# A change to a kernel

A Trainium2 kernel in Tile. Each change is traced through the code before it is run; then its result is given, and at the end why.

## The inputs

From the reference program:

~~~python
D_MODEL = 1024
BATCH = 1
SEQ = 4096
DEPTH = 1
D_HYENA = 768
D_LRU = 768
D_MIX = D_HYENA + D_LRU
N_HYENA_GROUPS = 12
N_LRU_HEADS = 12
LRU_HEAD_DIM = D_LRU // N_LRU_HEADS
D_IN = 4 * D_HYENA + 2 * D_LRU
HYENA_SHORT_CONV = 3
LRU_CONV = 4
FILTER_EMB_DIM = 33
FILTER_BANDS = (FILTER_EMB_DIM - 1) // 2
FILTER_HIDDEN = 64
FILTER_TARGET = 1e-2
FAST_DECAY_PCT = 0.3
SLOW_DECAY_PCT = 1.5
MIN_DECAY = math.log(FILTER_TARGET) / FAST_DECAY_PCT
MAX_DECAY = math.log(FILTER_TARGET) / SLOW_DECAY_PCT
LRU_C = 8.0
EPS = 1e-6
kernel_name = "hymba_hyena_rglru_bidir_block"
_drawn_inputs = setup_inputs
def setup_inputs(seed: int = 0) -> dict:
    key = jax.random.key(seed)
    ks = iter(jax.random.split(key, 40))
    f32 = jnp.float32
    def nrm(shape, scale):
        return jax.random.normal(next(ks), shape, f32) * scale
    x = jax.random.normal(next(ks), (BATCH, SEQ, D_MODEL), f32)
    a_c = jax.random.uniform(next(ks), (DEPTH, 2, D_LRU), f32, 0.9, 0.999)
    a_base = a_c ** (1.0 / LRU_C)
    lru_lam = jnp.log(a_base) - jnp.log1p(-a_base)
    return {
        "x": x,
        "norm_g": 1.0 + nrm((DEPTH, D_MODEL), 0.02),
        "w_in": nrm((DEPTH, D_MODEL, D_IN), D_MODEL ** -0.5),
        "hy_conv_w": nrm((DEPTH, HYENA_SHORT_CONV, 3 * D_HYENA), HYENA_SHORT_CONV ** -0.5),
        "hy_conv_b": nrm((DEPTH, 3 * D_HYENA), 0.02),
        "flt_w1": nrm((DEPTH, FILTER_EMB_DIM, FILTER_HIDDEN), FILTER_EMB_DIM ** -0.5),
        "flt_b1": nrm((DEPTH, FILTER_HIDDEN), 0.02),
        "flt_f1": 1.0 + nrm((DEPTH, FILTER_HIDDEN), 0.02),
        "flt_w2": nrm((DEPTH, FILTER_HIDDEN, FILTER_HIDDEN), FILTER_HIDDEN ** -0.5),
        "flt_b2": nrm((DEPTH, FILTER_HIDDEN), 0.02),
        "flt_f2": 1.0 + nrm((DEPTH, FILTER_HIDDEN), 0.02),
        "flt_w3": nrm((DEPTH, FILTER_HIDDEN, FILTER_HIDDEN), FILTER_HIDDEN ** -0.5),
        "flt_b3": nrm((DEPTH, FILTER_HIDDEN), 0.02),
        "flt_f3": 1.0 + nrm((DEPTH, FILTER_HIDDEN), 0.02),
        "flt_w4": nrm((DEPTH, FILTER_HIDDEN, 2 * D_HYENA), FILTER_HIDDEN ** -0.5),
        "hy_skip": nrm((DEPTH, D_HYENA), 0.5),
        "lru_conv_w": nrm((DEPTH, LRU_CONV, D_LRU), LRU_CONV ** -0.5),
        "lru_conv_b": nrm((DEPTH, D_LRU), 0.02),
        "lru_wa": nrm((DEPTH, 2, N_LRU_HEADS, LRU_HEAD_DIM, LRU_HEAD_DIM), LRU_HEAD_DIM ** -0.5),
        "lru_ba": nrm((DEPTH, 2, D_LRU), 0.02),
        "lru_wx": nrm((DEPTH, 2, N_LRU_HEADS, LRU_HEAD_DIM, LRU_HEAD_DIM), LRU_HEAD_DIM ** -0.5),
        "lru_bx": nrm((DEPTH, 2, D_LRU), 0.02),
        "lru_lam": lru_lam,
        "hy_out_g": 1.0 + nrm((DEPTH, D_HYENA), 0.02),
        "lru_out_g": 1.0 + nrm((DEPTH, D_LRU), 0.02),
        "w_out": nrm((DEPTH, D_MIX, D_MODEL), D_MIX ** -0.5),
        "final_g": 1.0 + nrm((D_MODEL,), 0.02),
    }
def setup_inputs(seed=0):
    import zlib
    import numpy as np
    out = dict(_drawn_inputs(seed))
    spreads = {}
    factors = {'norm_g': 3.19,
     'hy_conv_b': 4.44,
     'flt_b1': 8.0,
     'flt_f1': 8.0,
     'flt_b2': 8.0,
     'flt_f2': 8.0,
     'flt_b3': 8.0,
     'flt_f3': 64.0,
     'lru_ba': 25.488,
     'lru_bx': 23.331,
     'hy_out_g': 35.928,
     'lru_out_g': 33.237,
     'final_g': 7.85}
    for name, (base, spread) in spreads.items():
        noise = np.random.default_rng([zlib.crc32(name.encode()), seed]).standard_normal(out[name].shape)
        drawn = base * np.exp(spread * noise) if base else spread * noise
        out[name] = __import__('jax').numpy.asarray(drawn.astype(out[name].dtype))
    for name, factor in factors.items():
        out[name] = (out[name] * factor).astype(out[name].dtype)
    return out
~~~

## The kernel

This version passes the check below.

~~~python
import itertools
import math
from contextlib import ExitStack
import numpy as np
import concourse.bass as bass
import concourse.tile as tile
from concourse import mybir
from concourse.masks import make_identity
from concourse._compat import with_exitstack
F32 = mybir.dt.float32
F32R = mybir.dt.float32r
AF = mybir.ActivationFunctionType
ALU = mybir.AluOpType
PSUM = bass.MemoryType.PSUM
DRAM = bass.MemoryType.DRAM
P = 128
L = 4096
D = 1024
C = 768
CB = C // P
KT = D // P
TC = 512
NCH = L // TC
NX = 12
S3 = 0.85
AHEAD = 3
EPS = 1e-6
TWO_PI = 2.0 * math.pi
CW1 = 6.28125
CW2 = float(np.float32(np.floor((TWO_PI - CW1) * 2.0 ** 22) / 2.0 ** 22))
CW3 = float(np.float32(TWO_PI - CW1 - CW2))
MAGIC = 1.5 * 2.0 ** 23
PI_LO = 3.1415925
def shape_constants():
    f = np.float32
    t = np.linspace(0.0, 1.0, L, dtype=f)
    w = f(2.0 * math.pi / L) * np.arange(L, dtype=f)
    bands = np.linspace(1e-4, 15, 16, dtype=f)
    ang = (w[:, None] * bands[None, :]).astype(f).astype(np.float64)
    z = np.concatenate([t[:, None], np.cos(ang), -np.sin(ang)], 1).astype(f)
    zf = np.zeros((P, L), f)
    zf[:33] = z.T
    zf[64:97, 1:] = z[:0:-1].T
    tn = np.zeros((P, 64), f)
    tn[:64] = -t.reshape(64, 64)
    trev = np.ones(L, f)
    trev[1:] = t[:0:-1]
    tn[64:] = -trev.reshape(64, 64)
    lo, hi = math.log(1e-2) / 0.3, math.log(1e-2) / 1.5
    absd = np.abs(np.linspace(lo, hi, C, dtype=f))[None, :]
    pp = np.arange(128)[:, None].astype(np.float64)
    k1 = np.arange(64)[None, :].astype(np.float64)
    fa = np.zeros((128, 128))
    fa[:, :64] = np.cos(TWO_PI * pp * k1 / 128)
    fa[:, 64:] = -np.sin(TWO_PI * pp * k1 / 128)
    fa[:, 64] = np.cos(math.pi * pp[:, 0])
    j = np.arange(64)
    tb = np.zeros((128, 65, 128))
    ib = np.zeros((128, 65, 128))
    for k in range(65):
        th = TWO_PI * ((j[:, None] * (k + 128 * j[None, :])) % 8192) / 8192
        c, s = np.cos(th), np.sin(th)
        if k == 0 or k == 64:
            r = 0 if k == 0 else 64
            tb[r:r + 64, k, :64] = c
            tb[r:r + 64, k, 64:] = -s
        else:
            tb[:64, k, :64] = c
            tb[:64, k, 64:] = -s
            tb[64:, k, :64] = s
            tb[64:, k, 64:] = c
        wre = np.concatenate([c.T, s.T], 1)
        wim = np.concatenate([-s.T, c.T], 1)
        if k == 0:
            wre[:, 64:] = 0
            wim[:, 64:] = 0
        if k == 64:
            wre = np.concatenate([np.zeros((64, 64)), c.T], 1)
            wim = np.concatenate([np.zeros((64, 64)), -s.T], 1)
        ib[:64, k], ib[64:, k] = wre, wim
    p64 = np.arange(64)[None, :].astype(np.float64)
    kk = np.arange(64)[:, None].astype(np.float64)
    fi = np.zeros((128, 64))
    fi[:64] = 2 * np.cos(TWO_PI * kk * p64 / 128) / 8192
    fi[0] = 1.0 / 8192
    fi[64:] = -2 * np.sin(TWO_PI * kk * p64 / 128) / 8192
    fi[64] = np.cos(math.pi * p64[0]) / 8192
    return dict(c_zf=zf, c_tn=tn, c_absd=absd.astype(f), c_fa=fa.astype(f), c_tb=tb.astype(f),
                c_ib=ib.astype(f), c_fi=fi.astype(f))
@with_exitstack
def tile_hymba_block(ctx: ExitStack, tc: tile.TileContext, a: dict, out: bass.AP, dbg=None):
    nc = tc.nc
    dram = ctx.enter_context(tc.tile_pool(name="dram", bufs=1, space=DRAM))
    cst = ctx.enter_context(tc.tile_pool(name="cst", bufs=1))
    xs = [[dram.tile([P, 2, TC], F32, name=f"xs{n}_{kt}") for kt in range(KT)] for n in range(NCH)]
    xb_d = [dram.tile([P, L], F32, name=f"xbd{b}") for b in range(CB)]
    ut_d = dram.tile([L, C], F32, name="utd")
    x0_d = [dram.tile([P, L], F32, name=f"x0d{b}") for b in range(CB)]
    y_d = [[dram.tile([P, L], F32, name=f"yd{r}_{b}") for b in range(CB)] for r in range(2)]
    yf_d = [dram.tile([P, L], F32, name=f"yfd{b}") for b in range(CB)]
    s_d = [dram.tile([2, CB, P, TC], F32, name=f"sd{n}") for n in range(NCH)]
    ef_d = dram.tile([2, 64, 64, C], F32, name="efd")
    eu_d = dram.tile([2, 64, 64, C], F32, name="eud")
    ey_d = dram.tile([2, 64, 64, C], F32, name="eyd")
    ident = cst.tile([P, P], F32, name="ident")
    make_identity(nc, ident)
    ones = cst.tile([P, 1], F32, name="ones")
    nc.vector.memset(ones, 1.0)
    epsb = cst.tile([P, 1], F32, name="epsb")
    nc.vector.memset(epsb, EPS)
    rn = cst.tile([P, CB], F32, name="rn")
    main = ctx.enter_context(tc.tile_pool(name="main", bufs=1))
    psctx = ExitStack()
    pcfg = dict(pool=psctx.enter_context(tc.tile_pool(name="psa", bufs=1, space=PSUM)), mm=3, aux=2)
    right = ExitStack()
    xpool = right.enter_context(tc.tile_pool(name="xpool", bufs=1, side="right"))
    NW = 10
    def mm_ps():
        return pcfg["pool"].tile([P, TC], F32, name="mm", bufs=pcfg["mm"])
    def aux_ps():
        return pcfg["pool"].tile([P, 2, 512], F32, name="aux", bufs=pcfg["aux"])
    blocks = lambda ap: ap.rearrange("(b c) -> b c", c=P)
    rows2 = lambda ap: ap.rearrange("d (b c) -> (d b) c", c=P)
    groups = [
        [("ng", blocks(a["norm_g"][0]), 8), ("lcw", rows2(a["lru_conv_w"][0]), 24), ("lcb", blocks(a["lru_conv_b"][0]), 6),
         ("hcw", rows2(a["hy_conv_w"][0]), 54), ("hcb", blocks(a["hy_conv_b"][0]), 18)],
        [("ba", rows2(a["lru_ba"][0]), 12), ("bx", rows2(a["lru_bx"][0]), 12), ("lam", rows2(a["lru_lam"][0]), 12),
         ("hog", blocks(a["hy_out_g"][0]), 6), ("log", blocks(a["lru_out_g"][0]), 6)]
        + [(n, a["flt_" + n], 1) for n in ("b1", "f1", "b2", "f2", "b3", "f3")],
    ]
    par = {}
    def load_params(gi, eng):
        rows = cst.tile([P, P], F32, name="rows", bufs=2)
        nc.vector.memset(rows, 0.0)
        cols = cst.tile([P, P], F32, name=f"cols{gi}")
        r0 = 0
        for name, src, n in groups[gi]:
            w = src.shape[-1]
            for q in range(0, P, w):
                eng.dma_start(rows[r0:r0 + n, q:q + w], src)
            par[name] = (cols, r0)
            r0 += n
        ps = aux_ps()[:, 0, 0:P]
        nc.tensor.transpose(ps, rows, ident)
        nc.vector.tensor_copy(cols, ps)
    def prm(name, i):
        t, c0 = par[name]
        return t[:, c0 + i:c0 + i + 1]
    half_b = cst.tile([P, 24], F32, name="half_b")
    sp4 = cst.tile([P, 12], F32, name="sp4")
    nsp4 = cst.tile([P, 12], F32, name="nsp4")
    fb = cst.tile([P, 3], F32, name="fb")
    def derived_params():
        nc.vector.tensor_scalar(half_b, par["ba"][0][:, 0:24], 0.5, None, op0=ALU.mult)
        for li in range(3):
            nc.vector.tensor_tensor(fb[:, li:li + 1], prm(f"b{li + 1}", 0), prm(f"f{li + 1}", 0), ALU.mult)
        t = lambda n: cst.tile([P, 12], F32, name="sp_" + n)
        lam = par["lam"][0][:, par["lam"][1]:par["lam"][1] + 12]
        e = t("e")
        nc.scalar.activation(e, lam, AF.Abs)
        nc.scalar.activation(e, e, AF.Exp, scale=-1.0)
        s = t("s")
        nc.vector.tensor_scalar(s, e, 2.0, None, op0=ALU.add)
        nc.vector.reciprocal(s, s)
        nc.vector.tensor_tensor(s, e, s, ALU.mult)
        s2 = t("s2")
        nc.vector.tensor_tensor(s2, s, s, ALU.mult)
        acc = t("acc")
        nc.vector.memset(acc, 1.0 / 17)
        for k in range(15, 0, -2):
            nc.vector.tensor_tensor(acc, acc, s2, ALU.mult)
            nc.vector.tensor_scalar(acc, acc, 1.0 / k, None, op0=ALU.add)
        nc.vector.tensor_tensor(acc, acc, s, ALU.mult)
        nc.vector.tensor_scalar(e, lam, -1.0, 0.0, op0=ALU.mult, op1=ALU.max)
        nc.vector.scalar_tensor_tensor(acc, acc, 2.0, e, op0=ALU.mult, op1=ALU.add)
        nc.vector.tensor_scalar(sp4, acc, 4.0, None, op0=ALU.mult)
        nc.vector.tensor_scalar(nsp4, acc, -4.0, None, op0=ALU.mult)
    halo = cst.tile([P, 24, 3], F32, name="halo")
    nc.gpsimd.memset(halo, 0.0)
    def phase_x():
        tiles = []
        with tc.tile_pool(name="xp", bufs=1, side="right") as xp:
            for n in range(NCH):
                xt = [xp.tile([P, D], F32, name="xt", bufs=4) for _ in range(4)]
                ss = xp.tile([P, 4], F32, name="ss", bufs=2)
                for q in range(4):
                    t0 = n * TC + q * P
                    nc.sync.dma_start(xt[q], a["x"][0, t0:t0 + P, :])
                    sq = xp.tile([P, D], mybir.dt.bfloat16, name="sq", bufs=1)
                    nc.scalar.activation(sq, xt[q], AF.Square, accum_out=ss[:, q:q + 1])
                rt = xp.tile([P, 4], F32, name="rt", bufs=2)
                nc.scalar.activation(rt, ss, AF.Sqrt, bias=epsb, scale=1.0 / D)
                nc.vector.reciprocal(rt, rt)
                for q in range(4):
                    nc.vector.tensor_scalar(xt[q], xt[q], rt[:, q:q + 1], None, op0=ALU.mult)
                chunk = []
                for kt in range(0, KT, 2):
                    ps = aux_ps()
                    for h in range(2):
                        for q in range(4):
                            nc.tensor.transpose(ps[:, h, q * P:(q + 1) * P], xt[q][:, (kt + h) * P:(kt + h + 1) * P], ident)
                    for h in range(2):
                        g = prm("ng", kt + h)
                        x = xpool.tile([P, 2, TC], F32R, name="x", bufs=NX)
                        nc.scalar.activation(x[:, 0], ps[:, h], AF.Copy, scale=g)
                        nc.vector.scalar_tensor_tensor(x[:, 1], ps[:, h], g, x[:, 0].bitcast(F32),
                                                       op0=ALU.mult, op1=ALU.subtract)
                        nc.sync.dma_start(xs[n][kt + h], x.bitcast(F32))
                        chunk.append(x)
                yield n, chunk
    def load_x(n):
        chunk = []
        for kt in range(KT):
            x = xpool.tile([P, 2, TC], F32R, name="x", bufs=NX)
            nc.sync.dma_start(x.bitcast(F32), xs[n][kt])
            chunk.append(x)
        return chunk
    def load_w(e):
        stg = xpool.tile([P, KT, P], F32, name="s4", bufs=2)
        nc.sync.dma_start(stg, a["w_in"][0][:, e * P:(e + 1) * P].rearrange("(k p) e -> p k e", p=P))
        w = main.tile([P, 2, KT, P], F32R, name="w", bufs=NW)
        nc.vector.tensor_copy(w[:, 0], stg)
        nc.vector.tensor_tensor(w[:, 1], stg, w[:, 0].bitcast(F32), ALU.subtract)
        return w
    def inproj(es, chunks=None):
        get = lambda n: load_x(n) if chunks is None else next(chunks)[1]
        nxt = get(0)
        wt = {e: load_w(e) for e in es}
        for n in range(NCH):
            x = nxt
            for i, e in enumerate(es):
                if i == AHEAD and n + 1 < NCH:
                    nxt = get(n + 1)
                w = wt[e]
                ps = mm_ps()
                for kt in range(KT):
                    nc.tensor.matmul(ps, lhsT=w[:, 0, kt, :], rhs=x[kt][:, 0], start=kt == 0, stop=False)
                    nc.tensor.matmul(ps, lhsT=w[:, 0, kt, :], rhs=x[kt][:, 1], start=False, stop=False)
                    nc.tensor.matmul(ps, lhsT=w[:, 1, kt, :], rhs=x[kt][:, 0], start=False, stop=kt == KT - 1)
                consume(n, e, ps)
                yield
        if chunks is not None:
            for _ in chunks:
                pass
    def conv(n, hi, ps, w, b):
        K = len(w)
        last = n == NCH - 1
        R = xpool.tile([P, TC + 8], F32, name="raw", bufs=2)
        nc.gpsimd.tensor_copy(R[:, 0:K - 1], halo[:, hi, 0:K - 1])
        nc.scalar.activation(R[:, K - 1:K - 1 + TC], ps, AF.Copy)
        if last:
            nc.gpsimd.memset(R[:, K - 1 + TC:TC + 2 * K - 3], 0.0)
        else:
            nc.gpsimd.tensor_copy(halo[:, hi, 0:K - 1], R[:, TC:TC + K - 1])
        skip = K - 2 if n == 0 else 0
        N = TC + (K - 2 if last else 0)
        y = xpool.tile([P, TC + 8], F32, name="cv", bufs=3)
        nc.scalar.activation(y[:, :N], R[:, 0:N], AF.Identity, scale=w[0], bias=b)
        for k in range(1, K):
            nc.vector.scalar_tensor_tensor(y[:, :N], R[:, k:k + N], w[k], y[:, :N], op0=ALU.mult, op1=ALU.add)
        return y, skip, N, n * TC - (K - 2)
    def store_conv(res, dst):
        y, skip, N, t0 = res
        nc.sync.dma_start(dst[:, t0 + skip:t0 + N], y[:, skip:N])
    hold = {}
    def store_u(b, res):
        y, skip, N, t0 = res
        dst = ut_d[:, b * P:(b + 1) * P]
        ps = pcfg["pool"].tile([P, 4, P], F32, name="tp", bufs=1)
        for q in range(4):
            nc.tensor.transpose(ps[:, q, :], y[:, q * P:(q + 1) * P], ident)
        th = xpool.tile([P, 4, P], F32, name="ut", bufs=2)
        nc.scalar.activation(th, ps, AF.Copy)
        if skip:
            nc.sync.dma_start(dst[0:P - 1], th[1:, 0, :])
            nc.sync.dma_start(dst[P - 1:4 * P - 1].rearrange("(q t) c -> t q c", t=P), th[:, 1:, :])
        else:
            nc.sync.dma_start(dst[t0:t0 + TC].rearrange("(q t) c -> t q c", t=P), th)
        if N > TC:
            ps = pcfg["pool"].tile([P, 4, P], F32, name="tp", bufs=1)
            nc.tensor.transpose(ps[0:1, 0, :], y[:, TC:TC + 1], ident)
            th = xpool.tile([P, 4, P], F32, name="ut", bufs=2)
            nc.scalar.activation(th[0:1, 0], ps[0:1, 0], AF.Copy)
            nc.sync.dma_start(dst[L - 1:L], th[0:1, 0])
    def consume(n, e, ps):
        if 24 <= e < 30:
            i = e - 24
            store_conv(conv(n, 18 + i, ps, [prm("lcw", 6 * k + i) for k in range(4)], prm("lcb", i)), xb_d[i])
        elif e < 18:
            r = conv(n, e, ps, [prm("hcw", 18 * k + e) for k in range(3)], prm("hcb", e))
            if e < 6:
                hold[e] = r
            elif e < 12:
                store_conv(r, x0_d[e - 6])
            else:
                y, N = r[0], r[2]
                nc.vector.tensor_tensor(y[:, :N], y[:, :N], hold.pop(e - 12)[0][:, :N], ALU.mult)
                store_u(e - 12, r)
        else:
            g = xpool.tile([P, TC + 8], F32, name="cv", bufs=3)
            nc.scalar.activation(g[:, :TC], ps, AF.Silu)
            r, i = (0, e - 18) if e < 24 else (1, e - 30)
            nc.sync.dma_start(s_d[n][r, i], g[:, :TC])
    def phase_lru():
        T = 1024
        NT = L // T
        with tc.tile_pool(name="lru", bufs=1) as lp:
            for b in range(CB):
                wg = lp.tile([P, 4, P], F32, name="wg")
                nc.gpsimd.memset(wg, 0.0)
                for d in range(2):
                    for gi, nm in enumerate(("lru_wa", "lru_wx")):
                        for hh in range(2):
                            nc.sync.dma_start(wg[64 * hh:64 * hh + 64, 2 * d + gi, 64 * hh:64 * hh + 64],
                                              a[nm][0, d, 2 * b + hh])
                for d in range(2):
                    c = d * CB + b
                    col = lambda t: t[:, c:c + 1]
                    order = list(range(NT)) if d == 0 else list(range(NT - 1, -1, -1))
                    prev = None
                    for pair in (order[0:2], order[2:4]):
                        part = []
                        for n in pair:
                            sl = slice(n * T, (n + 1) * T)
                            xb = lp.tile([P, T], F32, name="xb", bufs=2)
                            nc.sync.dma_start(xb, xb_d[b][:, sl])
                            aa = lp.tile([P, T], F32, name="aa", bufs=3)
                            bb = lp.tile([P, T], F32, name="bb", bufs=3)
                            th = lp.tile([P, T], F32, name="th", bufs=2)
                            m2 = lp.tile([P, T], F32, name="m2", bufs=2)
                            for gi, t in enumerate((th, bb)):
                                ps = aux_ps()
                                for h in range(2):
                                    nc.tensor.matmul(ps[:, h], lhsT=wg[:, 2 * d + gi, :], rhs=xb[:, h * 512:(h + 1) * 512],
                                                     start=True, stop=True)
                                nc.scalar.activation(t, ps.rearrange("p h t -> p (h t)"), AF.Tanh, scale=0.5,
                                                     bias=half_b[:, 12 * gi + c:12 * gi + c + 1])
                            nc.scalar.activation(aa, th, AF.Exp, scale=col(nsp4), bias=col(nsp4))
                            nc.scalar.activation(th, th, AF.Tanh, scale=col(sp4), bias=col(sp4))
                            nc.vector.tensor_tensor(m2, aa, aa, ALU.mult)
                            nc.vector.scalar_tensor_tensor(m2, m2, 1.0, th, op0=ALU.add, op1=ALU.mult)
                            nc.vector.scalar_tensor_tensor(bb, bb, 1.0, xb, op0=ALU.add, op1=ALU.mult)
                            part.append((n, sl, aa, bb, m2))
                            yield
                        for _, _, _, _, m2 in part:
                            nc.scalar.activation(m2, m2, AF.Sqrt, scale=0.25)
                        for n, sl, aa, bb, m2 in part:
                            if n == order[0]:
                                f = 0 if d == 0 else T - 1
                                nc.vector.memset(m2[:, f:f + 1], 0.5)
                            nc.vector.tensor_tensor(bb, bb, m2, ALU.mult)
                            if d == 0:
                                ini = 0.0 if prev is None else prev[:, T - 1:T]
                                nc.vector.tensor_tensor_scan(bb, aa, bb, ini, op0=ALU.mult, op1=ALU.add)
                                nc.sync.dma_start(yf_d[b][:, sl], bb)
                            else:
                                hf = lp.tile([P, T], F32, name="hf", bufs=1)
                                nc.sync.dma_start(hf, yf_d[b][:, sl])
                                ini = 0.0 if prev is None else prev[:, 0:1]
                                nc.vector.tensor_tensor_scan(bb[:, ::-1], aa[:, ::-1], bb[:, ::-1], ini,
                                                             op0=ALU.mult, op1=ALU.add)
                                nc.vector.tensor_tensor(hf, hf, bb, ALU.add)
                                nc.sync.dma_start(y_d[1][b][:, sl], hf)
                            prev = bb
                        yield
    NH = 384
    def hv(t):
        return t[:, :, 0:NH]
    def cv2(t):
        return t.rearrange("p (h c) -> p h c", h=2)
    def phase_filter():
        with ExitStack() as st:
            hid = []
            for i in range(2):
                t = main.tile([P, 2, KT, P], F32R, name="w", bufs=NW).bitcast(F32).rearrange("p a b c -> p (a b c)")
                nc.sync.dma_start(t, a["c_zf"][:, i * 2048:(i + 1) * 2048])
                hid.append(t)
            yield
            with tc.tile_pool(name="flm", bufs=1) as fm:
                T = 1024
                for li, (nm, kk_) in enumerate((("w1", 33), ("w2", 64), ("w3", 64))):
                    wb = fm.tile([P, P], F32, name="b" + nm)
                    nc.vector.memset(wb, 0.0)
                    nc.sync.dma_start(wb[0:kk_, 0:64], a["flt_" + nm][0])
                    nc.sync.dma_start(wb[64:64 + kk_, 64:], a["flt_" + nm][0])
                    for n in range(L // T):
                        hc = hid[n // 2][:, n % 2 * T:(n % 2 + 1) * T]
                        ps = aux_ps()
                        for q in range(2):
                            nc.tensor.matmul(ps[:, q], lhsT=wb, rhs=hc[:, q * 512:(q + 1) * 512], start=True, stop=True)
                        ar = fm.tile([P, T], F32, name="ar", bufs=2)
                        nc.scalar.activation(ar, ps.rearrange("p h t -> p (h t)"), AF.Identity, scale=prm(f"f{li + 1}", 0),
                                             bias=fb[:, li:li + 1])
                        kk = fm.tile([P, T], F32, name="kk", bufs=2)
                        nc.vector.tensor_scalar(kk, ar, 1.0 / TWO_PI, MAGIC, op0=ALU.mult, op1=ALU.add)
                        nc.vector.tensor_scalar(kk, kk, MAGIC, None, op0=ALU.subtract)
                        for cw in (CW1, CW2, CW3):
                            nc.vector.scalar_tensor_tensor(ar, kk, -cw, ar, op0=ALU.mult, op1=ALU.add)
                        nc.vector.tensor_scalar(ar, ar, PI_LO, -PI_LO, op0=ALU.min, op1=ALU.max)
                        nc.scalar.activation(hc, ar, AF.Sin)
                        yield
                nc.vector.memset(hid[0][64:, 0:1], 0.0)
            fw = st.enter_context(tc.tile_pool(name="flt", bufs=1))
            w4 = fw.tile([P, C], F32, name="w4")
            nc.sync.dma_start(w4[0:64, :], a["flt_w4"][0, :, 0:C])
            nc.sync.dma_start(w4[64:, :], a["flt_w4"][0, :, C:2 * C])
            absd = fw.tile([P, C], F32, name="absd")
            nc.sync.dma_start(absd, a["c_absd"].partition_broadcast(P)[:, 0, :])
            tn = fw.tile([P, 64], F32, name="tn")
            nc.sync.dma_start(tn, a["c_tn"])
            fa = fw.tile([P, P], F32, name="fa")
            nc.sync.dma_start(fa, a["c_fa"])
            lhs = []
            for i in range(3):
                t = fw.tile([P, 2, 64], F32, name=f"lh{i}")
                nc.gpsimd.memset(t, 0.0)
                lhs.append(t)
            hv3 = [t.rearrange("k (p j) -> k p j", j=64) for t in hid]
            ev = ef_d.rearrange("r k j c -> (r k) j c")
            JB = 1
            kw = fw.tile([P, JB + 1, C], F32, name="kw", bufs=2)
            nc.vector.memset(kw[:, JB, :], 0.0)
            for grp in list(range(1, 64 // JB)) + [0]:
                for jj in range(JB):
                    j = grp * JB + jj
                    lh = lhs[j % 3]
                    for i in range(2):
                        for q in range(2):
                            nc.gpsimd.tensor_copy(lh[64 * i:64 * i + 64, i, 32 * q:32 * q + 32],
                                                  hv3[q][64 * i:64 * i + 64, :, j])
                    win = fw.tile([P, C], F32, name="win", bufs=2)
                    nc.scalar.activation(win, absd, AF.Exp, scale=tn[:, j:j + 1])
                    ps = aux_ps()
                    for h in range(2):
                        nc.tensor.matmul(ps[:, h, :NH], lhsT=lh.rearrange("k h p -> k (h p)"), rhs=w4[:, h * NH:(h + 1) * NH],
                                         start=True, stop=True)
                    nc.vector.tensor_tensor(cv2(kw[:, jj]), hv(ps), cv2(win), ALU.mult)
                kn = fw.tile([P, JB + 1, C], F32, name="kw", bufs=2)
                acc = kn[:, JB, :]
                nc.vector.tensor_reduce(acc, kw.rearrange("p j c -> p c j"), axis=mybir.AxisListType.X, op=ALU.add,
                                        apply_absolute_value=True)
                if grp == 0:
                    pn = aux_ps()[:, 0, 0:CB]
                    for b in range(CB):
                        nc.tensor.matmul(pn[:, b:b + 1], lhsT=acc[:, b * P:(b + 1) * P], rhs=ones, start=True, stop=True)
                    nc.vector.tensor_scalar(rn, pn, EPS, None, op0=ALU.add)
                    nc.vector.reciprocal(rn, rn)
                    skr = fw.tile([P, C], F32, name="win", bufs=2)[0:1]
                    nc.sync.dma_start(skr, a["hy_skip"])
                    pr = aux_ps()
                    for h in range(2):
                        nc.tensor.matmul(pr[0:1, h, :NH], lhsT=ones, rhs=acc[:, h * NH:(h + 1) * NH], start=True, stop=True)
                    nc.vector.scalar_tensor_tensor(cv2(skr), hv(pr)[0:1], EPS, cv2(skr), op0=ALU.add, op1=ALU.mult)
                    nc.vector.tensor_tensor(kw[0:1, 0, :], kw[0:1, 0, :], skr, ALU.add)
                stg = fw.tile([P, JB, C], F32, name="stg", bufs=2)
                for jj in range(JB):
                    ps = aux_ps()
                    for h in range(2):
                        nc.tensor.matmul(ps[:, h, :NH], lhsT=fa, rhs=kw[:, jj, h * NH:(h + 1) * NH], start=True, stop=True)
                    nc.scalar.activation(cv2(stg[:, jj]), hv(ps), AF.Copy)
                nc.sync.dma_start(ev[:, grp * JB:(grp + 1) * JB, :], stg)
                kw = kn
                yield 0.8
    def phase_u():
        JB = 2
        with tc.tile_pool(name="uu", bufs=1) as up:
            f0 = up.tile([P, P], F32, name="f0")
            nc.sync.dma_start(f0[0:64], a["c_fa"][0:64])
            nc.sync.dma_start(f0[64:], a["c_fa"][0:64])
            fu = up.tile([P, 2, P], F32R, name="fu")
            nc.vector.tensor_copy(fu[:, 0], f0)
            nc.vector.tensor_tensor(fu[:, 1], f0, fu[:, 0].bitcast(F32), ALU.subtract)
            ev = eu_d.rearrange("r k j c -> (r k) j c")
            uv = ut_d.rearrange("(p j) c -> p j c", j=64)
            for g in range(64 // JB):
                ui = up.tile([64, JB, C], F32, name="uin", bufs=3)
                nc.sync.dma_start(ui, uv[:, g * JB:(g + 1) * JB, :])
                t = up.tile([P, JB, C], F32R, name="ut", bufs=2)
                nc.vector.tensor_copy(t[0:64], ui)
                nc.vector.tensor_tensor(t[64:], ui, t[0:64].bitcast(F32), ALU.subtract)
                stg = up.tile([P, JB, C], F32, name="ustg", bufs=3)
                for j in range(JB):
                    ps = aux_ps()
                    for h in range(2):
                        for w in range(2):
                            nc.tensor.matmul(ps[:, h, :NH], lhsT=fu[:, w], rhs=t[:, j, h * NH:(h + 1) * NH],
                                             start=w == 0, stop=w == 1)
                    nc.scalar.activation(cv2(stg[:, j]), hv(ps), AF.Copy)
                nc.sync.dma_start(ev[:, g * JB:(g + 1) * JB, :], stg)
                yield 3.0
    sgn = cst.tile([P, 1], F32, name="sgn")
    nc.vector.memset(sgn[0:64], -1.0)
    nc.vector.memset(sgn[64:], 1.0)
    def phase_mid():
        with tc.tile_pool(name="mid", bufs=1) as mp:
            def load(src, s, name):
                t = mp.tile([P, C], F32, name=name, bufs=3)
                nc.sync.dma_start(t, src[:, s].rearrange("r j c -> r j c"))
                return t
            def tabs(k):
                r = []
                for nm in ("c_tb", "c_ib"):
                    t = mp.tile([P, P], F32, name=nm, bufs=3)
                    nc.sync.dma_start(t, a[nm][:, k, :])
                    r.append(t)
                return r
            def dft(w, t):
                ps = aux_ps()
                for h in range(2):
                    nc.tensor.matmul(ps[:, h, :NH], lhsT=w, rhs=t[:, h * NH:(h + 1) * NH], start=True, stop=True)
                return hv(ps)
            def spectrum(ef, eu, tb):
                ph = dft(tb, ef)
                ha = mp.tile([P, C], F32, name="ha", bufs=2)
                hb = mp.tile([P, C], F32, name="hb", bufs=2)
                nc.scalar.activation(cv2(ha)[0:64], ph[0:64], AF.Copy)
                nc.vector.tensor_copy(cv2(ha)[64:], ph[0:64])
                nc.scalar.activation(cv2(hb)[64:], ph[64:], AF.Copy)
                nc.scalar.activation(cv2(hb)[0:64], ph[64:], AF.Copy)
                pu = dft(tb, eu)
                us = mp.tile([P, C], F32, name="us", bufs=2)
                nc.scalar.activation(cv2(us)[0:64], pu[64:], AF.Copy)
                nc.vector.tensor_copy(cv2(us)[64:], pu[0:64])
                r = mp.tile([P, C], F32, name="r", bufs=2)
                nc.vector.tensor_tensor(cv2(r), pu, cv2(ha), ALU.mult)
                nc.gpsimd.tensor_tensor(us, us, hb, ALU.mult)
                nc.vector.scalar_tensor_tensor(r, us, sgn, r, op0=ALU.mult, op1=ALU.add)
                return r
            def inverse(terms, s):
                ps = aux_ps()
                for h in range(2):
                    for m, (w, t) in enumerate(terms):
                        nc.tensor.matmul(ps[:, h, :NH], lhsT=w, rhs=t[:, h * NH:(h + 1) * NH], start=m == 0,
                                         stop=m == len(terms) - 1)
                o = mp.tile([P, C], F32, name="o", bufs=2)
                nc.scalar.activation(cv2(o), hv(ps), AF.Copy)
                nc.sync.dma_start(ey_d[:, s].rearrange("r j c -> r j c"), o)
            pend = None
            for k in range(64):
                ef, eu = load(ef_d, k, "ef"), load(eu_d, k, "eu")
                terms = []
                for kk in ((0, 64) if k == 0 else (k,)):
                    tb, ib = tabs(kk)
                    terms.append((ib, spectrum(ef, eu, tb)))
                    yield 1.5
                if pend is not None:
                    inverse(*pend)
                yield 1.5
                pend = (terms, k)
            inverse(*pend)
    def phase_iy():
        JB = 16
        with tc.tile_pool(name="iy", bufs=1) as ip:
            fi = ip.tile([P, 64], F32, name="fi")
            nc.sync.dma_start(fi, a["c_fi"])
            ev = ey_d.rearrange("r k j c -> (r k) j c")
            for b in range(CB):
                y = ip.tile([P, L], F32, name="yh", bufs=2)
                nc.sync.dma_start(y, x0_d[b])
                for g in range(64 // JB):
                    ps = aux_ps().rearrange("p h (j q) -> p (h j) q", q=64)
                    for j in range(JB):
                        if j % 8 == 0:
                            e = ip.tile([P, 8, P], F32, name="e", bufs=5)
                            j0 = g * JB + j
                            nc.sync.dma_start(e, ev[:, j0:j0 + 8, b * P:(b + 1) * P])
                        nc.tensor.matmul(ps[:, j, :], lhsT=e[:, j % 8, :], rhs=fi, start=True, stop=True)
                    v = y.rearrange("c (p j) -> c p j", j=64)[:, :, g * JB:(g + 1) * JB]
                    nc.vector.scalar_tensor_tensor(v, ps.rearrange("c j p -> c p j"), rn[:, b:b + 1], v,
                                                   op0=ALU.mult, op1=ALU.mult)
                    yield 5.5
                nc.sync.dma_start(y_d[0][b], y)
    def phase_out():
        T = 256
        with tc.tile_pool(name="oa", bufs=1) as oa, tc.tile_pool(name="ob", bufs=1, side="right") as ob:
            gfin = ob.tile([P, D], F32, name="gfin")
            nc.sync.dma_start(gfin, a["final_g"].partition_broadcast(P))
            wos = []
            for i in range(2 * CB):
                stg = ob.tile([P, D], F32, name="ostg", bufs=2)
                nc.sync.dma_start(stg, a["w_out"][0, i * P:(i + 1) * P, :])
                g = prm("hog", i) if i < CB else prm("log", i - CB)
                w = (main.tile([P, 2, KT, P], F32R, name="w", bufs=NW) if i < NW
                     else ob.tile([P, 2, KT, P], F32R, name=f"w{i}")).rearrange("p h k e -> p h (k e)")
                nc.scalar.activation(w[:, 0], stg, AF.Copy, scale=g)
                nc.vector.scalar_tensor_tensor(w[:, 1], stg, g, w[:, 0].bitcast(F32), op0=ALU.mult, op1=ALU.subtract)
                wos.append(w)
            for m in range(L // T):
                os_ = []
                for q in range(2):
                    o = ob.tile([P, D], F32, name="o", bufs=4)
                    nc.sync.dma_start(o, a["x"][0, m * T + q * P:m * T + (q + 1) * P, :])
                    os_.append(o)
                for r in range(2):
                    S = oa.tile([P, CB, T], F32, name="S", bufs=2)
                    y = oa.tile([P, CB, T], F32, name="y", bufs=2)
                    t0 = m * T % TC
                    nc.sync.dma_start(S, s_d[m * T // TC][r].rearrange("i p t -> p i t")[:, :, t0:t0 + T])
                    for b in range(CB):
                        nc.sync.dma_start(y[:, b, :], y_d[r][b][:, m * T:(m + 1) * T])
                    nc.vector.tensor_tensor(S, S, y, ALU.mult)
                    nc.scalar.activation(y, y, AF.Square)
                    A = oa.tile([P, 2, CB, T], F32R, name="A", bufs=2)
                    nc.scalar.activation(A[:, 0], S, AF.Copy)
                    nc.vector.tensor_tensor(A[:, 1], S, A[:, 0].bitcast(F32), ALU.subtract)
                    sy = oa.tile([P, T], F32, name="sy", bufs=2)
                    nc.vector.tensor_reduce(sy, y.rearrange("p b t -> p t b"), axis=mybir.AxisListType.X, op=ALU.add)
                    pss = mm_ps()[:, 0:2]
                    for q in range(2):
                        nc.tensor.matmul(pss[:, q:q + 1], lhsT=sy[:, q * P:(q + 1) * P], rhs=ones, start=True, stop=True)
                    rr = ob.tile([P, 2], F32, name="rr", bufs=4)
                    nc.scalar.activation(rr, pss, AF.Sqrt, scale=1.0 / C, bias=epsb)
                    nc.vector.reciprocal(rr, rr)
                    for q in range(2):
                        ps = aux_ps()
                        for h in range(2):
                            sl = slice(h * 512, (h + 1) * 512)
                            for b in range(CB):
                                w = wos[r * CB + b]
                                ht, lt = A[:, 0, b, q * P:(q + 1) * P], A[:, 1, b, q * P:(q + 1) * P]
                                nc.tensor.matmul(ps[:, h], lhsT=ht, rhs=w[:, 0, sl], start=b == 0, stop=False)
                                nc.tensor.matmul(ps[:, h], lhsT=ht, rhs=w[:, 1, sl], start=False, stop=False)
                                nc.tensor.matmul(ps[:, h], lhsT=lt, rhs=w[:, 0, sl], start=False, stop=b == CB - 1)
                        o = os_[q]
                        nc.vector.scalar_tensor_tensor(o, ps.rearrange("p h c -> p (h c)"), rr[:, q:q + 1], o,
                                                       op0=ALU.mult, op1=ALU.add)
                for q in range(2):
                    o = os_[q]
                    sq = ob.tile([P, D], F32, name="osq", bufs=2)
                    fs = ob.tile([P, 1], F32, name="fs", bufs=4)
                    nc.scalar.activation(sq, o, AF.Square, accum_out=fs)
                    nc.scalar.activation(fs, fs, AF.Sqrt, scale=1.0 / D, bias=epsb)
                    nc.vector.reciprocal(fs, fs)
                    nc.vector.scalar_tensor_tensor(sq, o, fs, gfin, op0=ALU.mult, op1=ALU.mult)
                    nc.sync.dma_start(out[0, m * T + q * P:m * T + (q + 1) * P, :], sq)
    uvp = lambda i: [i, 12 + i]
    def weave(*streams):
        st = [[g, n, 0.0] for g, n in streams]
        while st:
            x = min(st, key=lambda v: v[2] / v[1])
            try:
                w = next(x[0])
                x[2] += 1.0 if w is None else w
            except StopIteration:
                st.remove(x)
    flt = phase_filter()
    p1 = inproj([24, 25, 26, 27, 28, 29] + uvp(0), phase_x())
    load_params(0, nc.gpsimd)
    for _ in range(4):
        next(p1)
    load_params(1, nc.sync)
    derived_params()
    next(flt)
    weave((itertools.islice(p1, 20), 20), (itertools.islice(flt, 12), 12))
    weave((p1, 40), (flt, 32 * 1.6))
    weave((inproj(uvp(1) + uvp(2) + uvp(3) + uvp(4) + uvp(5)), 80), (phase_lru(), 72))
    psctx.close()
    pcfg.update(pool=psctx.enter_context(tc.tile_pool(name="psb", bufs=1, space=PSUM)), mm=2, aux=3)
    weave((itertools.chain(inproj(list(range(6, 12)) + [18, 19, 20]), inproj([21, 22, 23] + list(range(30, 36)))), 144),
          (itertools.chain(phase_u(), phase_mid(), phase_iy()), (32 * 3.0 + 64 * 3.0 + 24 * 5.5) * S3))
    right.close()
    phase_out()
    psctx.close()
    if dbg:
        for name, dst in dbg.items():
            src = dict(x0=x0_d, xb=xb_d, yh=y_d[0], yl=y_d[1])[name]
            for b in range(CB):
                nc.sync.dma_start(dst[b * P:(b + 1) * P], src[b])
_INS = ['x', 'norm_g', 'w_in', 'hy_conv_w', 'hy_conv_b', 'flt_w1', 'flt_b1', 'flt_f1', 'flt_w2', 'flt_b2', 'flt_f2',
        'flt_w3', 'flt_b3', 'flt_f3', 'flt_w4', 'hy_skip', 'lru_conv_w', 'lru_conv_b', 'lru_wa', 'lru_ba', 'lru_wx',
        'lru_bx', 'lru_lam', 'hy_out_g', 'lru_out_g', 'w_out', 'final_g']
def kernel(**inputs):
    import concourse.bacc as _bacc
    from concourse.bass_utils import run_bass_kernel_spmd as _run
    nc = _bacc.Bacc("TRN2", target_bir_lowering=False, num_devices=1)
    arrays, args = {}, {}
    given = {name: np.ascontiguousarray(inputs[name]) for name in _INS}
    given.update(shape_constants())
    for name, v in given.items():
        arrays[f"in_{name}_dram"] = v
        args[name] = nc.dram_tensor(f"in_{name}_dram", v.shape, mybir.dt.from_np(v.dtype), kind="ExternalInput").ap()
    out = nc.dram_tensor("out_0_dram", (1, L, D), F32, kind="ExternalOutput").ap()
    with tile.TileContext(nc, schedule_with_timeline_sim=True) as tc:
        tile_hymba_block(tc, args, out)
    r = _run(nc, [arrays], core_ids=[0])
    return r.results[0]["out_0_dram"]
~~~

## The check

Each version is built for the chip and then run in the instruction-level simulator with its race detector on. The run must end, and the outputs must be finite and agree with the reference within bounds. A version can fail by a data race, a semaphore race, a deadlock, NaN or inf, wrong values, a read of memory that it has not written, or a refusal by the build. The simulator fills memory that was never written with NaN and refuses most reads of bytes that still belong to an earlier tile. Tile gives a tile its slot at its first write; tiles of one tag take their slots in the order in which the code first writes them, while other ready work may be reordered; a deadlock over slots is found when the kernel is built.

## Change 1, to the kernel above

~~~diff
--- before.py
+++ after.py
@@ -23,7 +23,7 @@
 NCH = L // TC
 NX = 12
 S3 = 0.85
-AHEAD = 3
+AHEAD = 7
 EPS = 1e-6
 TWO_PI = 2.0 * math.pi
 CW1 = 6.28125
@@ -194,19 +194,16 @@
                 for q in range(4):
                     nc.vector.tensor_scalar(xt[q], xt[q], rt[:, q:q + 1], None, op0=ALU.mult)
                 chunk = []
-                for kt in range(0, KT, 2):
-                    ps = aux_ps()
-                    for h in range(2):
-                        for q in range(4):
-                            nc.tensor.transpose(ps[:, h, q * P:(q + 1) * P], xt[q][:, (kt + h) * P:(kt + h + 1) * P], ident)
-                    for h in range(2):
-                        g = prm("ng", kt + h)
-                        x = xpool.tile([P, 2, TC], F32R, name="x", bufs=NX)
-                        nc.scalar.activation(x[:, 0], ps[:, h], AF.Copy, scale=g)
-                        nc.vector.scalar_tensor_tensor(x[:, 1], ps[:, h], g, x[:, 0].bitcast(F32),
-                                                       op0=ALU.mult, op1=ALU.subtract)
-                        nc.sync.dma_start(xs[n][kt + h], x.bitcast(F32))
-                        chunk.append(x)
+                for kt in range(KT):
+                    ps = mm_ps()
+                    for q in range(4):
+                        nc.tensor.transpose(ps[:, q * P:(q + 1) * P], xt[q][:, kt * P:(kt + 1) * P], ident)
+                    g = prm("ng", kt)
+                    x = xpool.tile([P, 2, TC], F32R, name="x", bufs=NX)
+                    nc.scalar.activation(x[:, 0], ps, AF.Copy, scale=g)
+                    nc.vector.scalar_tensor_tensor(x[:, 1], ps, g, x[:, 0].bitcast(F32), op0=ALU.mult, op1=ALU.subtract)
+                    nc.sync.dma_start(xs[n][kt], x.bitcast(F32))
+                    chunk.append(x)
                 yield n, chunk
     def load_x(n):
         chunk = []
~~~

### Trace

**Step 1, the diff by hunk.**
- Hunk 1: `AHEAD` goes from 3 to 7. It is read only in `inproj`, at `if i == AHEAD and n + 1 < NCH`, and moves the fetch of the next x chunk to trip i = 7.
- Hunk 2, PSUM: `phase_x` takes `mm_ps()` (tag "mm", `[P, 512]`, 3 slots) for each kt, in place of `aux_ps()` (tag "aux", two banks, 2 slots) for each pair of kt.
- Hunk 2, the rest: indices become `kt` instead of `kt + h`. Tag "x" (NX = 12 slots) and the DMA to `xs[n][kt]` stay, with eight x tiles per chunk as before.

**Step 2, does trip i = 7 exist in every call?** The lists have these lengths: `[24..29] + uvp(0)` is 8, `uvp(1)+...+uvp(5)` is 10, `range(6,12)` plus `[18,19,20]` is 9, and `[21,22,23]` plus `range(30,36)` is 9. Index 7 exists in all four, so `nxt` is refreshed for each n from 0 to 6 and no chunk is used twice. At n = 7 the guard stops the fetch. For the first list i = 7 is the last trip, e = 12.

**Step 3, shapes and banks.** One "mm" tile is 512 fp32, or 2 KiB, which is one bank. Four transposes fill columns 0-127, 128-255, 256-383 and 384-511 of it; kt runs 0 to 7, so `xt[q]` columns reach 1024. Pool "psa" holds 3 banks of mm, 2 x 2 of aux and 1 of tp: 8 in all, unchanged. The Trainium skill's PSUM page allows at most one tensor input in PSUM for a VectorE instruction; here `ps` is in PSUM, `x[:, 0]` in SBUF, and `g` is a pointer scalar that does not count. The scaled `AF.Copy` reads PSUM and writes SBUF, as ScalarE may. The operands are legal.

**Step 4, are values the same?** `prm("ng", kt)` and `xs[n][kt]` cover the same eight values that `kt + h` covered. `chunk` stays in kt order, which `x[kt]` in `inproj` relies on. Each transpose writes its own columns, and nothing accumulates between them. The arithmetic is unchanged.

**Step 5, first fetch.** `nxt = get(0)` runs `phase_x` to its first yield. It makes mm tiles #0 to #7 and x tiles X0 to X7. All 12 x slots are free at that point, so X0..X7 are written one after another. Each mm tile is freed once its Copy and its subtraction have read it, and #3 reuses the slot of #0 and so on. This chunk goes through.

**Step 6, trips i = 0 to 6 at n = 0.** Each makes one mm tile, #8 to #14, read by `consume` through `conv` (`nc.scalar.activation(R[...], ps, AF.Copy)`). These free in turn. X0..X7 are read by every trip, and remain held because trip i = 7 has yet to read them.

**Step 7, trip i = 7 at n = 0.** The fetch `nxt = get(n + 1)` is written before `ps = mm_ps()` of this same trip. In code order the mm tiles are therefore:
- #15..#22, the transposes of chunk 1 for kt = 0..7;
- #23, the projection for e = 12 over chunk 0.

The x tiles of chunk 1 are X8..X15. X8..X11 take the four slots still free, so #15..#18 drain. X12 (kt = 4) needs the slot of X0.

**Step 8, can X0's slot come free?** X0 is read by the DMA to `xs[0][0]`, by the subtraction, and by the matmuls `rhs=x[kt][:, 0]` and `rhs=x[kt][:, 1]` of all eight trips. The eighth is the matmul group of tile #23. So the first write of X12 (`nc.scalar.activation(x[:, 0], ps, AF.Copy, scale=g)`) must follow the matmuls into #23.

**Step 9, can #23 get its slot before that?** Tag "mm" has `mm=3` slots, and tiles of one tag are first written in code order. Tiles #19, #20 and #21 (kt = 4, 5, 6) can take the three slots: their transposes need only `xt` and `ident`. Their readers are the writes of X12, X13 and X14, none of which can run. Tile #22 (kt = 7) needs the slot of #19, freed only after X12 is written. Tile #23 comes after #22 and needs another of those slots.

The cycle is: X12 waits for X0's release, which waits for the matmuls into #23, which wait for a slot of mm held by #19..#21, which wait for X12..X14 to be written.

**Step 10, does another order escape it?** Could the scheduler issue the e = 12 matmuls ahead of the transposes? That would put #23 ahead of #19 in tag "mm", against the order of first writes. Could weaving help? `weave` interleaves only at yields, and no yield of `inproj` stands between `get(n + 1)` and `mm_ps()`. The filter stream uses aux, so it frees neither an mm slot nor an x slot. NX = 12 leaves just four spare x slots, and four blocked tiles exceed three mm slots.

**Step 11, why the older form did not meet this.** There `ps` for the transposes came from tag "aux". A blocked aux tile left "mm" open, so trips 3 to 7 could still read chunk 0 and release X0. Both changes matter: the shared tag makes the projection queue behind the blocked transposes.

**Step 12, the later calls with `load_x`.** There the fetch writes x tiles by DMA and takes no mm slot. X12-like tiles wait for the remaining trips, whose `mm_ps()` does not queue behind them. The later `AHEAD` costs overlap there, and no cycle through mm appears.

**Step 13, weighing.** Values, shapes and operand rules hold. The finding is the cycle of steps 7 to 9 at n = 0, reached on every schedule since it rests on slot counts and code order alone. It is met while slots are assigned, before any value can be compared, so the forecast is a deadlock over slots found at the build.

Verdict before the run: it deadlocks (chance of passing: 3 in 100).

### Result

The version deadlocked.

~~~text
DeadlockException: Deadlock detected!
Tile xt_1134 (needed by I-1139, InstDMACopy from kernel.py::188) is waiting for a slot of tag 'xt' (without tag= or offset=, a tile's tag is its name) of pool 'xp' (bufs=4); all of that tag's slots are held by xt_683, xt_684, xt_685, xt_686.
Tile raw_895 (needed by I-896, InstTensorCopy from kernel.py::246) is waiting for a slot of tag 'raw' (without tag= or offset=, a tile's tag is its name) of pool 'xpool' (bufs=2); all of that tag's slots are held by raw_804, raw_860.
Tile x_748 (needed by I-749, InstActivation from kernel.py::203) is waiting for a slot of tag 'x' (without tag= or offset=, a tile's tag is its name) of pool 'xpool' (bufs=12); all of that tag's slots are held by x_237, x_246, x_255, x_264, x_273, x_282, x_291, x_300, x_712, x_721, x_730, x_739.
Tile mm_770 (needed by I-771, InstMatmult from kernel.py::200) is waiting for a slot of tag 'mm' (without tag= or offset=, a tile's tag is its name) of pool 'psa' (bufs=3); all of that tag's slots are held by mm_743, mm_752, mm_761.
Tile w_4756 (needed by I-4757, InstTensorCopy from kernel.py::219) is waiting for a slot of tag 'w' (without tag= or offset=, a tile's tag is its name) of pool 'main' (bufs=10); all of that tag's slots are held by w_306, w_311, w_316, w_321, w_326, w_331, w_336, w_341, w_4746, w_4751.
Tile s4_4764 (needed by I-4765, InstDMACopy from kernel.py::217) is waiting for a slot of tag 's4' (without tag= or offset=, a tile's tag is its name) of pool 'xpool' (bufs=2); all of that tag's slots are held by s4_4754, s4_4759.
If the tiles on a line above must be live at the same time, raise bufs= for their tag or give some of them another tag.
  line 680, in kernel: with tile.TileContext(nc, schedule_with_timeline_sim=True) as tc:
~~~

## Trying a fix

Steps 7 to 9 found this: x_748 is X12, waiting on x_237, and mm_770 is tile #22, behind mm_743, mm_752 and mm_761 (#19 to #21). Trip 7's projection must take its mm tile before `get(n + 1)`; restoring `AHEAD = 3` would keep the cycle.

~~~diff
--- before.py
+++ after.py
@@ -227,6 +227,4 @@
             x = nxt
             for i, e in enumerate(es):
-                if i == AHEAD and n + 1 < NCH:
-                    nxt = get(n + 1)
                 w = wt[e]
                 ps = mm_ps()
@@ -236,4 +234,6 @@
                     nc.tensor.matmul(ps, lhsT=w[:, 1, kt, :], rhs=x[kt][:, 0], start=False, stop=kt == KT - 1)
                 consume(n, e, ps)
+                if i == AHEAD and n + 1 < NCH:
+                    nxt = get(n + 1)
                 yield
         if chunks is not None:
~~~

In the eight-trip call every matmul over chunk n now precedes the next fetch, so X12 waits only for readers whose mm tiles come earlier, and the transposes' tiles drain three at a time. Calls with nine or ten trips load x by DMA and hold no mm slot. Yields, values, SBUF and the 8 banks are unchanged. The remaining risk is a second cycle through another tag, such as `cv` or `xt`, hidden so far; none is apparent. Chance of passing: 92 in 100.

The patched version passed the check.

The run confirms that fetching after trip 7's `consume` removes the cycle and that no second one appears; it was not run on a chip. This cures the fault for the check and keeps `AHEAD = 7` and the "mm" transposes. It gives up the fetch ahead of that projection. "must take its mm tile before" is too strong: by the slot counts, `NX = 14` would leave it an mm slot, untested for space.

## Why change 1 failed

The rule from the stated check decides it: first writes of one tag keep code order. A projection written after transposes of its own tag therefore gets no slot while blocked ones hold all three, though its matmuls are what frees their destination. In the first kernel the transposes took `aux_ps()`, which left "mm" open to the projections even with the x slots full.

On a chip. The build stops while the instructions are being ordered, so no program exists and nothing reaches a chip.

The trace in hindsight. The forecast was right, by the right cause; steps 7 to 9 decided it and hold. Step 11 is false where it says "Both changes matter": by the same counts the shared tag alone closes the cycle, since at `AHEAD = 3` trips 3 to 7 still have to read X0 and their mm tiles follow the blocked transposes. Neither change was run alone. The deadlock bears out step 10: no reordering or weaving escaped it. The patched version passed with both changes in place and the fetch written after the eighth projection.

To carry over. When a prefetch is moved onto another stage's slot tag, count the tiles of that tag that are first written before the consumer that frees the prefetch's destination slots and that must wait for those slots to drain. If that consumer needs a slot of the same tag too, the cycle closes when they are at least as many as the tag's slots: here four kt tiles met three slots.
